# A change to a kernel

A Trainium2 kernel in raw Bass. Each change is traced through the code before it is run; then its result is given, and at the end why.

## The inputs

From the reference program:

~~~python
D_MODEL = 1024
BATCH = 1
SEQ = 256
DEPTH = 2
HEAD_DIM = 64
MOBA_HEADS = 8
SB_HEADS = 8
MOBA_WIDTH = MOBA_HEADS * HEAD_DIM
SB_WIDTH = SB_HEADS * HEAD_DIM
ATTN_IN = 3 * (MOBA_WIDTH + SB_WIDTH)
ATTN_OUT = MOBA_WIDTH + SB_WIDTH
MOBA_BLOCK = 256
MOBA_TOPK = 3
MOBA_Q_CHUNK = 32
SB_Q_BLOCK = 128
ROPE_THETA = 500000.0
ROPE_DIMS = HEAD_DIM // 4
GDN_HEADS = 8
GDN_HEAD_DIM = 128
GDN_WIDTH = GDN_HEADS * GDN_HEAD_DIM
GDN_IN = 4 * GDN_WIDTH + 2 * GDN_HEADS
GDN_CONV = 4
GDN_CHUNK = 64
FFN_HIDDEN = -(-8 * D_MODEL // (3 * 256)) * 256
N_EVEN = (DEPTH + 1) // 2
N_ODD = DEPTH // 2
EPS = 1e-6
CTX_LEN = 256
GRID_W = 64
D_FF = 2816
N_MOD = 9
D_MIX = 1024
F_GROUPS = 4
F_GROUP_DIM = 64
F_W = F_GROUPS * F_GROUP_DIM
CONV_HEADS = 4
CONV_HEAD_DIM = 64
CONV_W = CONV_HEADS * CONV_HEAD_DIM
CONV_K = 3
MLA_HEADS = 8
QK_NOPE = 64
QK_ROPE = 32
V_DIM = 64
Q_LORA = 384
KV_LORA = 256
MLA_OUT = MLA_HEADS * V_DIM
ROPE_BASE = 10000.0
AXIS_ROPE = QK_ROPE // 2
Q_BLOCK = 128
def setup_inputs(seed=0):
    out = dict(first_inputs(seed))
    for name, value in second_inputs(seed + 1).items():
        if name != "x":
            out[name + "_2"] = value
    return out
def setup_inputs(seed=0):
    import zlib
    import numpy as np
    out = dict(_drawn_inputs(seed))
    spreads = {}
    factors = {'norm_mix_g': 2.749,
     'gdn_norm_g': 4.95,
     'ctx_2': 3.817,
     'ffn1_norm_2': 8.0,
     'mix_norm_2': 5.676,
     'q_norm_2': 38.927,
     'kv_norm_2': 41.057,
     'ffn2_norm_2': 42.153,
     'final_norm_2': 8.129}
    for name, (base, spread) in spreads.items():
        noise = np.random.default_rng([zlib.crc32(name.encode()), seed]).standard_normal(out[name].shape)
        drawn = base * np.exp(spread * noise) if base else spread * noise
        out[name] = jnp.asarray(drawn.astype(out[name].dtype))
    for name, factor in factors.items():
        out[name] = (out[name] * factor).astype(out[name].dtype)
    return out
~~~

## The kernel

This version passes the check below. Parts that the changes do not touch are left out, as marked.

~~~python
from contextlib import ExitStack
import numpy as np
import concourse.bass as bass
from concourse import mybir
F32 = mybir.dt.float32
F32R = mybir.dt.float32r
I32 = mybir.dt.int32
ACT = mybir.ActivationFunctionType
ALU = mybir.AluOpType
AX_X = mybir.AxisListType.X
P = 128
D = 1024
KD = D // P
T = 256
NT = T // P
FFN = 2816
EPS = 1e-6
NEG = -1e30
HEADS = 8
DH = 64
SCALE = DH ** -0.5
GD = 128
MLA_QK = 96
# ... lines 24 to 31 left out
FIRST_UNITS = 4
FIRST = 4
HALF = 512
ADA_A, NORM_BANK = 4, 7
W = T + 2
EARLY = 3
# ... lines 38 to 43 stand in the diff
    dict(order=(8, 9, 10, 0, 1, 4, 6, 2, 5, 11, 12, 13, 7, 3), kv=9, kr=11, f=3, q_sums=6, kv_sums=12, q_rstd=7, kv_rstd=13,
         features=(7, 8), turn=12, rope=13, parts={8: (0, 2), 9: (2, 3)}, late=(3, 7)),
)
FFN_PARTS = ((0, 8), (8, 8), (16, 6))
def constants():
# ... lines 49 to 51 left out
    c["ident"] = (p == f) * 1.0
# ... lines 53 to 60 left out
    late = np.where(f <= p, 0.0, NEG)
# ... lines 62 to 66 left out
    swap = np.zeros((P, P))
# ... lines 68 to 101 left out
    at, cols = {}, []
    for name, a in c.items():
        at[name] = (sum(x.shape[1] for x in cols), a.shape[1])
# ... lines 105 to 114 left out
    at = {}
# ... lines 116 to 122 left out
    def __init__(self, kind, weight, kt, n, tokens, row0=0, offsets=None, stride=BODY * P, loads=None, **more):
        self.kind, self.weight, self.kt, self.n, self.tokens = kind, weight, kt, n, tokens
# ... lines 125 to 135 left out
    st = [("setup",), ("modulation", "first", 0, FIRST_UNITS)]
    def ffn(w_in, w_out, layer, tokens, norm, half=None, feeds=None, early=None):
# ... lines 138 to 159 left out
    for layer in range(2):
# ... lines 161 to 182 left out
WIDES = ((6, "attention", 6), (10, "attention", 7), (22, "delta", 7), (26, "delta", 7))
SECOND = 2 * 2 * MOD1
# ... lines 185 to 189 left out
    for unit0, count, first, last in HOSTS:
# ... lines 191 to 265 left out
def build(nc, dram, out, stages):
# ... lines 267 to 270 left out
    with ExitStack() as stack:
# ... lines 272 to 291 left out
        cond_wide = sb("cond_wide", [P, KD, 32])
        wide_rows = [nc.alloc_sbuf_tensor_at(name, [P, KD * 2 * W], F32, offset=int(h_at))
# ... lines 294 to 302 left out
        def at(name, kib, shape, dt=F32):
            offset = (base + 63) // 64 * 64 + int(kib * 1024)
            size = int(np.prod(shape[1:])) * 4
            assert offset + size <= limit, (name, offset + size - limit)
            return nc.alloc_sbuf_tensor_at(name, shape, dt, offset=offset)
# ... lines 308 to 312 left out
        normed = at("normed", 41.5, [P, 4, W])
        rstd_2 = at("rstd_2", 48, [P, 2, W])
        early_hi = at("early_hi", a_at, [P, KD, 2 * W], F32R)
        early_lo = at("early_lo", a_at + 16.125, [P, KD, 2 * W], F32R)
# ... lines 317 to 319 left out
        pos_i = at("pos_i", 56, [P, T], I32)
        ang = at("ang", 57, [P, 3, T])
        ada_first = at("ada_first", 22, [P, FIRST, FIRST_UNITS * HALF])
        y_out = at("y_out", 0, [P, 2, D])
# ... lines 324 to 335 stand in the diff
        qk_first = at("qk_first", 50.125, [P, 6, 2 * T])
        qk_last = at("qk_last", 36, [P, 2, 2 * T])
        inv_l = at("inv_l", 37, [P, 2, 4, P])
# ... lines 339 to 362 left out
        qh = at("qh", 0, [P, HEADS, 2 * T])
        kv = at("kv", 48, [P, HEADS, 2 * T])
        v_tok2 = at("v_tok2", 16, [P, 4, HEADS * DH])
        rot2 = at("rot2", 24, [P, 2, T])
# ... lines 367 to 369 left out
        ps = stack.enter_context(nc.psum_tensor("ps", [P, 8, 2 * T], F32))
        def rows_in(t, a, n):
            return t[:, a:a + KD * n].rearrange("p (k n) -> p k n", k=KD)
# ... lines 373 to 379 stand in the diff
        ident, ones = const("ident"), const("ones")
        s_in0 = sem("conditions_and_unit_matrices_loaded")
        s_in = sem("vectors_loaded")
# ... lines 383 to 400 left out
        s_wide = [sem(f"wide_rows_loaded_{k}") for k in range(2)]
# ... lines 402 to 419 left out
        def event(name):
            if name not in done:
                done[name] = sem(name)
            return done[name]
# ... lines 424 to 432 left out
        def link(eng, ins, who):
            steps[who][1] += 1
            ins.then_inc(steps[who][0], 1)
            eng.wait_ge(*steps[who])
# ... lines 437 to 447 left out
        def scaled_place(feeds, c):
# ... lines 449 to 452 left out
            return hi[:, :, c * W:c * W + W], lo[:, :, c * W:c * W + W]
        def blk(j, n=1):
            return proj[:, j * T:(j + n) * T]
        def wide_load(sp, n, k):
            i = KD * n + k
            if i >= 2:
                sp.wait_ge(event("modulation_rows_multiplied"), KD + i - 1)
# ... lines 460 to 467 stand in the diff
            pe.wait_ge(s_wide[i % 2], 32 * (i // 2 + 1))
# ... lines 469 to 476 stand in the diff
            act.wait_ge(event("modulation_rows_multiplied"), KD * (n + 2))
            nc.scalar.copy(ada_acc[:, 0], ps[:, WIDES[n][2], :]).then_inc(event("modulation_sums_copied"), 1)
        def wide_turned(pe, n):
            pe.wait_ge(event("modulation_sums_copied"), n + 2)
            for q in range(4):
                last = nc.tensor.transpose(ps[:, WIDES[n][2], q * P:(q + 1) * P], ada_acc[:, 0, q * P:(q + 1) * P], ident)
            last.then_inc(event("modulation_sums_turned"), 1)
        def wide_columns(dve, n):
            unit0, _, bank = WIDES[n]
            dve.wait_ge(event("modulation_sums_turned"), n + 2)
            turned = ps[:, bank, :].rearrange("p (q j r) -> p j q r", q=4, r=32)
            for j in range(0, 4, 2):
                u = unit0 + j
                for c in range(1 if u < SECOND else 2):
                    dst = mod1[:, 4 * u:4 * u + 8] if u < SECOND else mod2[:, c, 4 * (u - SECOND):4 * (u - SECOND) + 8]
                    last = nc.vector.tensor_copy(dst.rearrange("p (j q) -> p j q", q=4), turned[:, j:j + 2, :, 0 if u < SECOND else c + 1])
            last.then_inc(s_mod, 4)
        def rows_of(u):
# ... lines 495 to 520 stand in the diff
                    last = mm(bank[:, P:3 * P], q[r, P:T], k[r, :], start=True, stop=True)
                else:
                    mm(bank[:, 0:T], k[r, 0:P], q[r, :], start=True, stop=True)
                    last = mm(bank[:, T:3 * P], k[r, P:T], q[r, P:T], start=True, stop=True)
# ... lines 525 to 532 stand in the diff
                    for n in range(3):
                        last = tr(bank[:, n * P:(n + 1) * P], p[:, n * P:(n + 1) * P], ident)
                else:
                    mm(bank[:, 0:T], const("from"), p[:, 0:T], start=True, stop=False)
                    mm(bank[:, P:T], ones, p[:, T:3 * P], start=False, stop=True)
                    last = mm(bank[:, T:3 * P], const("from"), p[:, T:3 * P], start=True, stop=True)
# ... lines 539 to 546 stand in the diff
                bank = ps[r, 4 + (u // 2) % 2, :]
                w = pt[:, u % 2]
                mm(bank[:, 0:T], v_tok[:, 0, u * DH:(u + 1) * DH], w[:, 0:T], start=True, stop=False)
# ... lines 550 to 578 stand in the diff
                                         accum_out=stat[:, u, 5:6]).then_inc(event("exps"), 1)
                else:
                    link(act, nc.scalar.activation(p, s, ACT.Abs), "act")
                    link(act, nc.scalar.activation(p, p, ACT.Exp, scale=-1.0), "act")
                    nc.scalar.activation(p, p, ACT.Ln, bias=1.0).then_inc(event("exps"), 1)
            def out_weights(u):
                if u < 8:
                    act.wait_ge(event("middle"), u + 1)
                    nc.scalar.copy(pt[:, u % 2], ps[:, 2 + u % 2, 0:3 * P]).then_inc(event("weights_out"), 1)
# ... lines 588 to 619 stand in the diff
                    link(dve, V.tensor_reduce(stat[:, u, 1:2], s[:, P:3 * P], AX_X, ALU.max), "dve")
                    V.tensor_scalar(stat[:, u, 2:4], stat[:, u, 0:2], -1.0, None, ALU.mult).then_inc(event("scores_scaled"), 1)
                else:
# ... lines 623 to 629 stand in the diff
                    V.tensor_scalar(p[:, P:3 * P], p[:, P:3 * P], stat[:, u, 7:8], None, ALU.mult).then_inc(event("probs"), 1)
                else:
                    link(dve, V.scalar_tensor_tensor(out=p, in0=s, scalar=0.0, in1=p, op0=ALU.max, op1=ALU.add), "dve")
                    V.tensor_tensor(p, p, const("valid"), ALU.mult).then_inc(event("probs"), 1)
            def log_weights(u):
# ... lines 635 to 665 stand in the diff
        def delta_tensor(pe, st):
            mm, tr = nc.tensor.matmul, nc.tensor.transpose
            pe.wait_ge(s_evac, tiles_before(st))
            pe.wait_ge(s_mod, units_before(st))
# ... lines 670 to 788 left out
        def delta_squares(pool, lin):
            for j in range(8):
# ... lines 791 to 793 left out
                nc.gpsimd.tensor_tensor(sq[:, j % 2], blk(2 * j, 2), blk(2 * j, 2), ALU.mult).then_inc(event("qk_squared"), 1)
# ... lines 795 to 895 left out
        def delta_vector(dve, st, split):
# ... lines 897 to 912 left out
            def prepared(gr, s):
                dve.wait_ge(event("decays"), gr + 1)
                bank = lambda n: ps[:, 4 * s + n, :].rearrange("p (m n) -> p m n", m=4)
# ... lines 916 to 922 left out
            def merged(G, level, s):
                if level == 0:
                    dve.wait_ge(event("merge_bx"), G * 14 + s + 1)
                    V.tensor_tensor(inv_x[:, s], spread(ident, 4), ps[:, s, :].rearrange("p (m n) -> p m n", m=4), ALU.subtract)
                    V.tensor_tensor(inv_y[:, s], spread(ident, 4), inv_m[:, s], ALU.subtract).then_inc(event("merged"), 1)
# ... lines 928 to 930 left out
                v, bank = (inv_x, 2 + s) if level < 6 else (inv_y, 4 + s)
                V.tensor_tensor(v[:, s], v[:, s], ps[:, bank, :].rearrange("p (m n) -> p m n", m=4), ALU.subtract).then_inc(event("merged"), 1)
# ... lines 933 to 963 left out
            def gated(gr, s):
# ... lines 965 to 968 left out
                V.tensor_tensor(o_sq[:, s], o_sq[:, s], blk(24 + 2 * gr, 2), ALU.mult).then_inc(event("delta_gated"), 1)
# ... lines 970 to 993 left out
        def delta_gpsimd(pool, st):
            for G in range(2):
                for level in range(7):
                    for s in range(2):
# ... lines 998 to 1001 left out
                        nc.gpsimd.tensor_tensor(inv_m[:, s], inv_l[:, s], spread(const(f"merge{level}"), 4), ALU.mult).then_inc(event("merge_masked"), 1)
# ... lines 1003 to 1008 left out
        def mixer_step_tensor(pe, lin, t):
# ... lines 1010 to 1028 left out
            if t == at_["turn"]:
                pe.wait_ge(s_evac, g0 + at_["kr"] + 1)
                pe.wait_ge(event("latent_rstd"), 2 * layer + 1)
                mm(ps[:, 7, 0:T], const("swap2"), proj2[:, 13, 0:T], start=True, stop=True).then_inc(event("k_rotated"), 1)
# ... lines 1033 to 1041 left out
        def fourier_tokens(pe, layer, i):
            mm = nc.tensor.matmul
            pe.wait_ge(event("fourier_copied"), 4 * layer + 2 * (2 - layer))
            for k in range(NT):
# ... lines 1046 to 1054 stand in the diff
        def mixer_step_scalar(act, lin, t):
            layer = lin.weight[1]
            at_, n_s, g0 = MIXER_STEPS[layer], 2 - layer, lin.g0 - lin.more["first"]
            if t in latent_squares(layer):
# ... lines 1059 to 1073 left out
            for n, width, r, bank, count in sums:
                nc.scalar.activation(r[:, 0:n], r[:, 0:n], ACT.Exp, scale=-0.5).then_inc(event("latent_rstd"), 1)
            if t - 1 in at_["features"]:
                i = at_["features"].index(t - 1)
                act.wait_ge(event("fourier_features"), 4 * layer + i + 1)
                nc.scalar.copy(fm[:, i], ps[:, 4 + i % 2, :].rearrange("p (t n) -> p t n", t=NT)).then_inc(event("fourier_copied"), 1)
            for k in range(*at_["parts"].get(t, (0, 0))):
                latent_hi(act, layer, k)
        def latent_hi(act, layer, k):
            _, dst, c = latent_parts(2 - layer)[k]
            n = 10 * layer + k
            act.wait_ge(event("latent_scaled"), n + 1)
            nc.scalar.copy(lat_hi[:, dst, cols(c)], tmp[:, n % 4]).then_inc(event("latent_hi"), 1)
# ... lines 1087 to 1092 stand in the diff
                nc.scalar.copy(hi[:, 2 + f, 0:n_s * T], cv[:, f, 0:n_s * T]).then_inc(event("conv_hi"), 1)
            conv_out(0)
            for i in range(2 * n_s):
                act.wait_ge(event("fourier_done"), 4 * layer + i + 1)
                nc.scalar.copy(hi[:, i % 2, cols(i // 2)], ps[:, 4 + i, 0:T]).then_inc(event("mixed_hi"), 1)
# ... lines 1098 to 1100 left out
        def latent_scaled(dve, layer, k):
            n_s = 2 - layer
            block_, dst, c = latent_parts(n_s)[k]
            q = dst < 3
            dve.wait_ge(event("latent_rstd"), 2 * layer + (1 if q else 2))
            g = vec_at["q_norm_2"] + 3 * layer + dst if q else vec_at["kv_norm_2"] + 2 * layer + dst - 3
            nc.vector.scalar_tensor_tensor(out=tmp[:, (10 * layer + k) % 4], in0=proj2[:, block_, cols(c)], scalar=vec[:, g:g + 1],
                                           in1=(ssq if q else rstd)[:, cols(c)], op0=ALU.mult, op1=ALU.mult).then_inc(event("latent_scaled"), 1)
        def latent_lo(dve, layer, k):
            _, dst, c = latent_parts(2 - layer)[k]
            n = 10 * layer + k
            dve.wait_ge(event("latent_hi"), n + 1)
            nc.vector.tensor_tensor(lat_lo[:, dst, cols(c)], tmp[:, n % 4], lat_hi[:, dst, cols(c)].bitcast(F32), ALU.subtract).then_inc(event("lat_written"), 1)
# ... lines 1114 to 1128 left out
        def mixer_step_vector(dve, lin, t):
# ... lines 1130 to 1133 left out
            if t == 2:
                dve.wait_ge(event("latents_squared"), 5 * layer + 2)
                V.tensor_tensor(ssq[:, 0:n], sq[:, 0, 0:n], sq[:, 1, 0:n], ALU.add).then_inc(event("latents_added"), 1)
            if t == 3:
                dve.wait_ge(event("latents_squared"), 5 * layer + 3)
                dve.wait_ge(event("latents_added"), 3 * layer + 1)
                V.tensor_tensor(ssq[:, 0:n], ssq[:, 0:n], sq[:, 0, 0:n], ALU.add).then_inc(event("latents_added"), 1)
            if t == at_["kv"] + 2:
                dve.wait_ge(event("latents_squared"), 5 * layer + 5)
                V.tensor_tensor(rstd[:], sq[:, 0, :], sq[:, 1, :], ALU.add).then_inc(event("latents_added"), 1)
# ... lines 1144 to 1149 left out
            if t == at_["rope"]:
                dve.wait_ge(event("k_rotated"), layer + 1)
                link(dve, V.tensor_tensor(tmp2[:], ps[:, 7, 0:T], const("sin2"), ALU.mult), "dve")
                link(dve, V.tensor_tensor(proj2[:, 13, 0:T], proj2[:, 13, 0:T], const("cos2"), ALU.mult), "dve")
                V.tensor_tensor(proj2[:, 13, 0:T], proj2[:, 13, 0:T], tmp2[:], ALU.add).then_inc(event("k_roped"), 1)
# ... lines 1155 to 1161 left out
                dve.wait_ge(s_evac, g0 + t)
                convolved_rows(dve, layer, 1)
        def mixer_vector(dve, st):
            V = nc.vector
# ... lines 1166 to 1172 stand in the diff
                return V.tensor_tensor(lo[:, 2 + f, 0:n_s * T], cv[:, f, 0:n_s * T], hi[:, 2 + f, 0:n_s * T].bitcast(F32), ALU.subtract)
            conv_lo(0)
            for i in range(2 * n_s):
                dve.wait_ge(event("mixed_hi"), 4 * layer + i + 1)
# ... lines 1177 to 1179 left out
        def mla_units(st):
            units = [(h, 0, 0, 2 * T) for h in range(HEADS)]
            return units + ([(h, T, T, T) for h in range(HEADS)] if st[1] == 0 else [])
        def mla_base(st):
            return 0 if st[1] == 0 else 16
        def rotate_query(pe, lin, h):
            L = lin.weight[1]
            pe.wait_ge(s_evac, lin.g0 + h + 1)
            if h == 0:
                pe.wait_ge(event("mixed_lo"), L + 1)
            if h >= 2:
                pe.wait_ge(event("q_roped"), 8 * L + h - 1)
            nc.tensor.matmul(ps[:, 6 + h % 2, 0:T], const("swap2")[0:MLA_QK], qh[0:MLA_QK, h, 0:T], start=True, stop=True).then_inc(event("q_rotated"), 1)
        def turn_values(pe, lin, h):
            L = lin.weight[1]
            pe.wait_ge(s_evac, lin.g0 + h + 1)
            if h >= 2:
                pe.wait_ge(event("v_tok2_written"), 8 * L + h - 1)
            for t in range(4):
                last = nc.tensor.transpose(ps[:, 4 + h % 2, t * P:(t + 1) * P], kv[:, h, t * P:(t + 1) * P], ident)
            last.then_inc(event("v2_turned"), 1)
        def values_taken(act, L, h):
            act.wait_ge(event("v2_turned"), 8 * L + h + 1)
# ... lines 1203 to 1224 stand in the diff
            units, b0, L = mla_units(st), mla_base(st), mixer_base(st)
            h, q0, k0, nk = units[i]
            if i < 2:
                pe.wait_ge(event("q_roped"), 8 * L + 8)
# ... lines 1229 to 1231 left out
            if i < HEADS:
                pe.wait_ge(event("keys_whole"), 8 * L + h + 1)
            for t in range(NT):
                last = nc.tensor.matmul(ps[:, score_bank(st, i, t), 0:nk], qh[0:MLA_QK, h, q0 + t * P:q0 + (t + 1) * P], kv[0:MLA_QK, h, k0:k0 + nk],
# ... lines 1236 to 1240 left out
        def mla_tensor(pe, st, tile):
            mm, tr = nc.tensor.matmul, nc.tensor.transpose
            units, b0, L = mla_units(st), mla_base(st), mixer_base(st)
# ... lines 1244 to 1248 left out
            def middle(i):
                _, _, _, nk = units[i]
                pe.wait_ge(event("mla_probs"), b0 + i + 1)
                if i == 0:
                    pe.wait_ge(event("v_tok2_written"), 8 * L + 8)
# ... lines 1254 to 1288 left out
        def mla_scalar(act, st):
            units, b0, L = mla_units(st), mla_base(st), mixer_base(st)
# ... lines 1291 to 1303 left out
            for i in range(1, n + 2):
                if i < n:
                    exps(i)
                if i >= 3 and i % 2:
                    b = (i - 3) // 2
                    act.wait_ge(event("mla_pair"), b0 // 2 + b + 1)
                    nc.scalar.copy(mixed_rows(st)[0][:, 4 + b % 4, cols(b // 4)], ps[:, 6 + b % 2, 0:T]).then_inc(event("mla_hi"), 1)
                if i < n + 1:
                    nk = units[i - 1][3]
                    act.wait_ge(event("mla_turned"), b0 + i)
                    nc.scalar.copy(pt2[:, (i - 1) % 3, 0:nk // P, 0:P], ps[:, 4, 0:nk].rearrange("p (k n) -> p k n", n=P)).then_inc(event("mla_copied_act"), 1)
# ... lines 1315 to 1352 left out
        def _(sp):
            head = const_at["upto"][0]
            sp.dma_start(consts[:, 0:head], dram["constants"][:, 0:head]).then_inc(s_in0, 16)
            def first_rows(k):
                if k >= FIRST:
                    sp.wait_ge(event("modulation_rows_multiplied"), k - FIRST + 1)
                src = dram["ada_w"][0][k * P:(k + 1) * P, 0:FIRST_UNITS * HALF]
                sp.dma_start(ada_first[:, k % FIRST], src).then_inc(s_first[k % FIRST], 16)
            def load_table(n):
                a, b = (head + (table.shape[1] - head) * (n + i) // 8 for i in range(2))
                sp.dma_start(consts[:, a:b], dram["constants"][:, a:b]).then_inc(s_rest, 16)
            def load_small():
                sp.dma_start(pos_i[:], dram["positions"].to_broadcast([P, T])).then_inc(s_pos, 16)
                sp.dma_start(heads_c[:, 0, :], dram["gdn_a_log"].to_broadcast([P, HEADS])).then_inc(s_rest, 16)
                sp.dma_start(heads_c[:, 1, :], dram["gdn_dt_bias"].to_broadcast([P, HEADS])).then_inc(s_rest, 16)
            def load(lin, j):
                g = lin.g0 + j
                slot = g % RING
                if g >= RING:
                    sp.wait_ge(s_lo, g - RING + 1)
                rows = w_rows(lin)
                dst = raw[:, slot, 0:lin.kt * P].rearrange("p (k n) -> p k n", k=lin.kt)
                for to, col, n in lin.pieces(j):
                    sp.dma_start(dst[:, :, to:to + n], rows[:, :, col:col + n]).then_inc(s_raw[slot], 16)
# ... lines 1377 to 1382 left out
            def unit_pair(unit, k):
# ... lines 1384 to 1386 left out
                if used > 0:
                    sp.wait_ge(s_ada_use, used)
                sp.dma_start(ada_raw[:, k % 2], w[:, 2 * k:2 * k + 2, col:col + HALF]).then_inc(s_ada_in[k % 2], 16)
# ... lines 1390 to 1395 left out
            for i, st in enumerate(stages):
# ... lines 1397 to 1400 left out
                elif st[0] == "modulation":
                    for k in range(2):
                        first_rows(k)
                    sp.dma_start(x_in[:], dram["x"][0].rearrange("(t p) d -> p t d", p=P)).then_inc(s_xin, 16)
                    sp.dma_start(ctx_in[:], dram["ctx_2"][0].rearrange("(t p) d -> p t d", p=P)).then_inc(s_xin, 16)
                    for k in range(2, KD):
                        first_rows(k)
                elif st[0] in ("attention", "delta"):
# ... lines 1409 to 1414 left out
                    for n, k in wides[2:]:
                        wide_load(sp, n, k)
            rows = out[0].rearrange("(t p) d -> p t d", p=P)
            for half in range(2):
                sp.wait_ge(s_outc, half + 1)
                sp.wait_ge(event("output_scaled_2"), half + 1)
                cut = slice(half * D // 2, (half + 1) * D // 2)
                sp.dma_start(rows[:, :, cut], y_out[:, :, cut]).then_inc(s_out, 16)
            sp.wait_ge(s_out, 32)
        @block.gpsimd
        def _(pool):
            for st in stages:
# ... lines 1427 to 1434 stand in the diff
                        pool.wait_ge(s_sq, k + 1)
                        if k:
                            pool.wait_ge(event("input_squares_added"), k)
                            last = nc.gpsimd.tensor_tensor(ssq[:], ssq[:], sq[:, k % 2, :], ALU.add)
# ... lines 1439 to 1446 left out
        def _(pe):
            mm, tr = nc.tensor.matmul, nc.tensor.transpose
            def tile(lin, j, h_waits, part=None):
# ... lines 1450 to 1454 left out
                src = lin.more.get("source", "h")
# ... lines 1456 to 1517 left out
            def waits(lin):
                src = lin.more.get("source", "h")
# ... lines 1520 to 1560 left out
            for st in stages:
                if isinstance(st, Linear):
                    linear(st)
                elif st[0] == "setup":
                    pe.wait_ge(s_in0, 16 * (1 + len(VECTOR_TILES[0])))
                    tr(ps[:, 0, 0:P], vec_in[:, 0, :], ident).then_inc(s_vecT, 1)
# ... lines 1567 to 1641 left out
        def _(act):
            A = nc.scalar.activation
            def split(lin, j):
# ... lines 1645 to 1649 left out
                nc.scalar.copy(w_hi[:, slot, 0:n], raw[:, slot, 0:n]).then_inc(s_hi, 1)
            def convolved(lin, j):
                act.wait_ge(event("conv_done"), j + 1)
                A(proj[:, j * T:(j + 1) * T], y_conv[:, j % 2], ACT.Silu).then_inc(s_silu, 1)
            def epilogue(lin, j):
# ... lines 1655 to 1657 left out
                if lin.kind == "swiglu":
# ... lines 1659 to 1671 left out
                    else:
# ... lines 1673 to 1679 left out
                        nc.scalar.copy(a_hi[:, j // 2, a0:a0 + n], a_f[:, (j // 2) % 2, 0:n]).then_inc(s_ahi, 1)
                elif lin.kind == "query":
                    act.wait_ge(s_evac, lin.g0)
                    act.wait_ge(event("conv_mixed"), 2 * lin.weight[1] + 2)
                    act.wait_ge(s_tile, g + 1)
                    nc.scalar.copy(qh[0:MLA_QK, j, 0:n], ps[0:MLA_QK, slot, 0:n]).then_inc(s_evac, 1)
                elif lin.kind == "project":
                    act.wait_ge(s_tile, g + 1)
                    nc.scalar.copy(proj[:, j * T:(j + 1) * T], ps[:, slot, 0:n]).then_inc(s_evac, 1)
# ... lines 1689 to 1711 left out
            for st in stages:
                if isinstance(st, Linear):
                    for j in range(st.n):
                        nxt = tile_of(st.g0 + j + AHEAD + 1)
                        if nxt and not held(st, nxt):
                            split(*nxt)
                        epilogue(st, j)
                        if st.kind in ("delta_in", "delta_gate", "delta_ab"):
# ... lines 1720 to 1728 stand in the diff
                        for m in late:
                            k, c = norm_parts(norm, st)[m]
                            i = norm[4]["subs"] + m
                            act.wait_ge(s_nt, i + 1)
                            A(h_hi[:, k, cols(c)], tmp[:, i % 4], ACT.Identity, bias=coef[:, c, 1, k:k + 1]).then_inc(s_nhi, 1)
                        if st.g0 + j == 20:
                            act.wait_ge(s_ang, 1)
                            A(rope[:, 1, :], ang[:, 0, :], ACT.Sin).then_inc(s_rope, 1)
                            A(rope[:, 0, :], ang[:, 1, :], ACT.Sin, scale=-1.0, bias=const("half_pi")).then_inc(s_rope, 1)
                elif st[0] == "setup":
                    act.wait_ge(s_zero, 1)
                    for t, rows in enumerate(VECTOR_TILES):
                        r = 0
                        for name, k in rows:
                            if name.startswith("b_mod_2"):
                                layer = 1 if name.endswith("'") else 0
                                src = dram["b_mod_2"][layer:layer + 1]
                            else:
                                src = dram[name]
# ... lines 1748 to 1758 left out
                    for k in range(KD):
                        act.wait_ge(s_xT, k + 1)
                        nc.scalar.copy(x[:, k, :], ps[:, X_BANKS[k % 4], :]).then_inc(s_xcopy, 1)
# ... lines 1762 to 1765 left out
                elif st[0] == "modulation":
# ... lines 1767 to 1771 left out
                    nc.scalar.copy(ada_acc[:, 0], ps[:, ADA_A, :]).then_inc(event("modulation_sums_copied"), 1)
# ... lines 1773 to 1826 left out
        def _(dve):
# ... lines 1828 to 1852 left out
            def ada_sum(unit):
                dve.wait_ge(s_ada_T, row_unit[unit] + 1)
                for c in range(1 if unit < SECOND else 2):
                    dst = mod1[:, 4 * unit:4 * unit + 4] if unit < SECOND else mod2[:, c, 4 * (unit - SECOND):4 * (unit - SECOND) + 4]
# ... lines 1857 to 1888 left out
            def epilogue(lin, j):
                g, slot = split_slot(lin, j)
                n = lin.tokens
                bank = ps[:, slot, 0:n]
# ... lines 1893 to 1916 left out
                if half is not None:
# ... lines 1918 to 1934 left out
                    if kind in ("delta_ab", "delta_gate"):
                        dve.wait_ge(s_evac, g + 1)
                        V.tensor_scalar(blk(32 if kind == "delta_ab" else 24 + j), z[:, 0:T], z[:, T:T + 1], None, ALU.add).then_inc(event("gate_blocks"), 1)
# ... lines 1938 to 1943 left out
                if kind == "swiglu":
# ... lines 1945 to 1947 left out
                    if j % 2:
                        dve.wait_ge(s_tile, g + 1)
                        dve.wait_ge(s_silu, lin.silu0 + pair + 1)
                        V.tensor_tensor(a_f[:, pair % 2, 0:n], silu_g[:, pair % 2, 0:n], bank, ALU.mult).then_inc(s_evac, 1 if lin.more["early"] and pair == 1 else 2)
# ... lines 1952 to 1965 left out
                elif kind == "mixer_in":
                    V.tensor_copy(proj2[:, mixer_block(lin, j), 0:n], bank).then_inc(s_evac, 1)
                elif kind == "key_value":
                    V.tensor_copy(kv[:, j, 0:n], bank).then_inc(s_evac, 1)
# ... lines 1970 to 2020 left out
            def norm_lo(norm, lin, m):
# ... lines 2022 to 2024 left out
                V.scalar_tensor_tensor(out=normed_rows(norm)[1][:, k, cols(c)], in0=tmp[:, i % 4], scalar=coef[:, c, 1, k:k + 1],
                                       in1=normed_rows(norm)[0][:, k, cols(c)].bitcast(F32), op0=ALU.add, op1=ALU.subtract).then_inc(s_h, 1)
# ... lines 2027 to 2044 left out
            for st in stages:
                if isinstance(st, Linear):
# ... lines 2047 to 2053 left out
                    for j in range(st.n):
# ... lines 2055 to 2059 left out
                        for unit, k in pairs_at.get(st.g0 + j, ()):
                            ada_rows(unit, k)
                        if st.g0 + j == 16:
                            angles()
                        if st.kind in ("delta_in", "delta_gate", "delta_ab"):
# ... lines 2065 to 2084 stand in the diff
                        norm, late = late_parts(st, j)
                        for m in late:
                            norm_part(norm, st, m)
                        for m in late:
# ... lines 2089 to 2160 left out
def kernel(**inputs):
# ... lines 2162 to 2166 left out
    dram = {name: nc.dram_tensor(f"in_{name}", list(a.shape), mybir.dt.from_np(a.dtype), kind="ExternalInput").ap()
# ... lines 2168 to 2172 left out
~~~

## The check

Each version is built for the chip and then run in the instruction-level simulator with its race detector on. The run must end, and the outputs must be finite and agree with the reference within bounds. A version can fail by a data race, a semaphore race, a deadlock, NaN or inf, wrong values, a read of memory that it has not written, or a refusal by the build. The simulator fills memory that was never written with NaN and refuses most reads of bytes that still belong to an earlier tile.

## Change 1, to the kernel above

~~~diff
--- before.py
+++ after.py
@@ -38,6 +38,8 @@
 HOST_MARGIN = 6
 LN_EXP = "natural_log_exp_and_others"
 SUMS_AFTER = 0
+ROPE_ORDER = (0, 4, 1, 5, 2, 6, 3, 7)
+WIDES_FIRST = 2
 MIXER_STEPS = (
     dict(order=(8, 9, 10, 11, 12, 13, 0, 1, 4, 6, 2, 5, 7, 3), kv=3, kr=5, f=6, q_sums=6, kv_sums=6, q_rstd=7, kv_rstd=7,
          features=(7, 8, 9, 10), turn=8, rope=9, parts={8: (0, 2), 9: (2, 4), 10: (4, 6), 11: (6, 8), 12: (8, 10)}),
@@ -324,12 +326,12 @@
         proj = at("proj", 0, [P, 33 * T])
         rope = at("rope", 60, [P, 2, T])
         v_tok = at("v_tok", 33, [P, NT, D])
-        sc = at("sc", 41, [P, 2, 3 * P])
-        scn = at("scn", 44, [P, 2, 3 * P])
-        pr = at("pr", 47, [P, 2, 3 * P])
-        pt = at("pt", 50, [P, 2, 3 * P])
-        rot = at("rot", 53, [P, 2, T])
-        stat = at("stat", 55, [P, 16, 8])
+        sc = at("sc", 41, [P, 3, 3 * P])
+        scn = at("scn", 45.5, [P, 2, 3 * P])
+        pr = at("pr", 48.5, [P, 3, 3 * P])
+        pt = at("pt", 53, [P, 2, 3 * P])
+        rot = at("rot", 56, [P, 2, T])
+        stat = at("stat", 58, [P, 16, 8])
         y_conv = at("y_conv", 33, [P, 2, T])
         gates = at("gates", 35, [P, 8, 2, HEADS])
         z_conv = at("z_conv", 45.75, [P, 2, T])
@@ -373,7 +375,7 @@
         h_hi, h_lo = (rows_in(t, 0, 2 * T) for t in h_rows)
         h_both = [rows_in(t, 0, 2 * W) for t in h_rows]
         h_one = [[rows_in(t, i * KD * W, W) for t in h_rows] for i in range(2)]
-        wide_one = [rows_in(t, KD * W, W) for t in wide_rows]
+        wide_one = [t[:, KD * W:KD * W + 4 * HALF] for t in wide_rows]
         def const(name, k=None):
             a, n = const_at[name]
             return consts[:, a:a + n] if k is None else consts[:, a + k * T:a + (k + 1) * T]
@@ -460,8 +462,7 @@
             for j in range(2):
                 name, layer, col = modulation_rows(WIDES[n][0] + 2 * j)
                 src = dram[name][layer][k * P:(k + 1) * P, col:col + 2 * HALF]
-                dst = wide_one[i % 2][:, KD // 2 * j:KD // 2 * (j + 1), 0:T]
-                sp.dma_start(dst, src.rearrange("p (a n) -> p a n", a=KD // 2)).then_inc(s_wide[i % 2], 16)
+                sp.dma_start(wide_one[i % 2][:, 2 * HALF * j:2 * HALF * (j + 1)], src).then_inc(s_wide[i % 2], 16)
         def wide_products(pe, n, k):
             i = KD * n + k
             bank = WIDES[n][2]
@@ -469,8 +470,8 @@
             if k == 0 and any(w[2] == bank for w in WIDES[:n]):
                 pe.wait_ge(s_mod, 4 + max(w[0] for w in WIDES[:n] if w[2] == bank))
             for j in range(4):
-                last = nc.tensor.matmul(ps[32 * j:32 * j + 32, bank, :].rearrange("p (a n) -> p a n", a=2), cond_wide[:, k, :],
-                                        wide_one[i % 2][:, 2 * j:2 * j + 2, 0:T], start=(k == 0), stop=(k == KD - 1))
+                last = nc.tensor.matmul(ps[32 * j:32 * j + 32, bank, :], cond_wide[:, k, :],
+                                        wide_one[i % 2][:, HALF * j:HALF * (j + 1)], start=(k == 0), stop=(k == KD - 1))
             last.then_inc(event("modulation_rows_multiplied"), 1)
         def wide_copied(act, n):
             act.wait_ge(s_mod, WIDES[n][0])
@@ -495,26 +496,31 @@
             r = (u % 2) * DH
             q = u // 2 if u < 8 else 12 + (u - 8) // 2
             return slice(r, r + DH), q, q + 4
+        def wide_end(n):
+            return KD * n + KD - 1 - WIDES_FIRST
         def attention_tensor(pe, st):
             mm, tr = nc.tensor.matmul, nc.tensor.transpose
+            wide_products(pe, 0, 0)
             pe.wait_ge(s_evac, tiles_before(st))
             pe.wait_ge(s_mod, units_before(st))
             pe.wait_ge(s_rope, 2)
-            for j in range(4):
-                mm(ps[:, j, :], const("swap"), blk(2 * j, 2), start=True, stop=True).then_inc(event("rotated"), 1)
-            for m in range(4):
+            for n, j in enumerate((0, 4, 2, 6)):
+                mm(ps[:, 2 + n, :], const("swap"), blk(j, 2), start=True, stop=True).then_inc(event("rotated"), 1)
+            def turn_token_values(m):
+                if m:
+                    pe.wait_ge(event("v_tok_written"), m)
                 for i in range(2):
                     v = (8 if m < 2 else 20) + 2 * (m % 2) + i
                     for t in range(NT):
-                        last = tr(ps[:, 4 + m, (2 * i + t) * P:(2 * i + t + 1) * P], proj[:, v * T + t * P:v * T + (t + 1) * P], ident)
+                        last = tr(ps[:, 7, (2 * i + t) * P:(2 * i + t + 1) * P], proj[:, v * T + t * P:v * T + (t + 1) * P], ident)
                 last.then_inc(event("values_turned"), 1)
             def scores(u):
                 r, q, k = rows_of(u)
                 q, k = blk(q), blk(k)
                 bank = ps[:, u % 2, :]
-                if u < 2:
-                    pe.wait_ge(event("roped"), 8)
-                else:
+                if u < 8:
+                    pe.wait_ge(event("roped"), 2 * (u // 2) + 2)
+                if u >= 2:
                     pe.wait_ge(event("scores_scaled"), u - 1)
                 if u < 8:
                     mm(bank[:, 0:P], q[r, 0:P], k[r, 0:P], start=True, stop=True)
@@ -525,8 +531,10 @@
                 last.then_inc(event("scores"), 1)
             def middle(u):
                 bank = ps[:, 2 + u % 2, :]
-                p = pr[:, u % 2]
+                p = pr[:, u % 3]
                 pe.wait_ge(event("probs"), u + 1)
+                if u < 2:
+                    pe.wait_ge(event("roped"), 4)
                 if u >= 2:
                     pe.wait_ge(event("weights_out"), u - 1)
                 if u < 8:
@@ -539,8 +547,10 @@
                 last.then_inc(event("middle"), 1)
             def values(u):
                 pe.wait_ge(event("weights_out"), u + 1)
+                if u % 4 == 0:
+                    pe.wait_ge(event("v_tok_written"), u // 4 + 1)
                 if u == 0:
-                    pe.wait_ge(event("v_tok_written"), 4)
+                    pe.wait_ge(event("roped"), 8)
                 if u % 2 == 0 and u >= 4:
                     pe.wait_ge(s_h, st[1] + u // 2 - 1)
                 r = slice((u % 2) * DH, (u % 2 + 1) * DH)
@@ -550,29 +560,35 @@
                 last = mm(bank[:, P:T], v_tok[:, 1, u * DH:(u + 1) * DH], w[:, T:3 * P], start=False, stop=True)
                 if u % 2:
                     last.then_inc(event("pair_attended"), 1)
+            turn_token_values(0)
+            wide_products(pe, 0, 1)
             scores(0)
-            for i in range(18):
+            for i in range(19):
+                if i >= 3:
+                    values(i - 3)
                 if i + 1 < 16:
                     scores(i + 1)
+                if 1 <= i < 4:
+                    turn_token_values(i)
                 if 1 <= i < 17:
                     middle(i - 1)
-                    if i == 1:
+                n, k = divmod(WIDES_FIRST + i, KD)
+                if n < 2:
+                    if n and k == 0:
                         pe.wait_ge(event("v_tok_written"), 4)
-                    wide_products(pe, (i - 1) // KD, (i - 1) % KD)
-                if i >= 2:
-                    values(i - 2)
-                if i == KD + 2:
-                    wide_turned(pe, 0)
-            wide_turned(pe, 1)
+                    wide_products(pe, n, k)
+                for n in range(2):
+                    if i == wide_end(n) + 2:
+                        wide_turned(pe, n)
         def attention_scalar(act, st):
             act.preload_act_table_set(LN_EXP)
-            for m in range(4):
+            def token_values_taken(m):
                 act.wait_ge(event("values_turned"), m + 1)
                 dst = v_tok[:, :, 2 * m * P:(2 * m + 2) * P].rearrange("p t (i n) -> p i t n", i=2)
-                nc.scalar.copy(dst, ps[:, 4 + m, :].rearrange("p (i t n) -> p i t n", i=2, t=NT)).then_inc(event("v_tok_written"), 1)
+                nc.scalar.copy(dst, ps[:, 7, :].rearrange("p (i t n) -> p i t n", i=2, t=NT)).then_inc(event("v_tok_written"), 1)
             def exps(u):
                 act.wait_ge(event("scores_scaled"), u + 1)
-                s, p = sc[:, u % 2], pr[:, u % 2]
+                s, p = sc[:, u % 3], pr[:, u % 3]
                 if u < 8:
                     nc.scalar.activation(p[:, 0:P], s[:, 0:P], ACT.Exp, bias=stat[:, u, 2:3], accum_out=stat[:, u, 4:5])
                     nc.scalar.activation(p[:, P:3 * P], s[:, P:3 * P], ACT.Exp, bias=stat[:, u, 3:4],
@@ -588,32 +604,39 @@
                 else:
                     act.wait_ge(event("log_weights"), u - 7)
                     nc.scalar.activation(pt[:, u % 2], scn[:, u % 2], ACT.Exp).then_inc(event("weights_out"), 1)
-            for i in range(18):
+            token_values_taken(0)
+            for i in range(19):
                 if i < 16:
                     exps(i)
-                if 1 <= i < 17:
-                    out_weights(i - 1)
-                if i >= 3 and i % 2:
-                    b = (i - 3) // 2
+                if 1 <= i < 4:
+                    token_values_taken(i)
+                if 2 <= i < 18:
+                    out_weights(i - 2)
+                if i >= 4 and i % 2 == 0:
+                    b = (i - 4) // 2
                     act.wait_ge(event("pair_attended"), b + 1)
                     nc.scalar.copy(h_one[0][0][:, b, 0:T], ps[:, 4 + b % 2, 0:T]).then_inc(event("att_hi"), 1)
-                if i == KD + 1:
-                    wide_copied(act, 0)
-            wide_copied(act, 1)
+                for n in range(2):
+                    if i == wide_end(n) + 1:
+                        wide_copied(act, n)
         def attention_vector(dve, st):
             V = nc.vector
-            for j in range(8):
-                dve.wait_ge(event("rotated"), j // 2 + 1)
-                link(dve, V.tensor_tensor(rot[:, j % 2], ps[:, j // 2, (j % 2) * T:(j % 2 + 1) * T], rope[:, 1, :], ALU.mult), "dve")
-                dve.wait_ge(event("rope_cos_part"), j + 1)
-                V.tensor_tensor(blk(j), blk(j), rot[:, j % 2], ALU.add).then_inc(event("roped"), 1)
+            def roped(n):
+                j = ROPE_ORDER[n]
+                bank = 2 + (0, 2, 1, 3)[j // 2]
+                dve.wait_ge(event("rotated"), bank - 1)
+                if n >= 2:
+                    dve.wait_ge(event("roped"), n - 1)
+                link(dve, V.tensor_tensor(rot[:, n % 2], ps[:, bank, (j % 2) * T:(j % 2 + 1) * T], rope[:, 1, :], ALU.mult), "dve")
+                dve.wait_ge(event("rope_cos_part"), n + 1)
+                V.tensor_tensor(blk(j), blk(j), rot[:, n % 2], ALU.add).then_inc(event("roped"), 1)
             def front(u):
                 dve.wait_ge(event("scores"), u + 1)
-                if u >= 2:
-                    dve.wait_ge(event("probs"), u - 1)
-                if u >= 10:
-                    dve.wait_ge(event("sb_masked"), u - 9)
-                s, bank = sc[:, u % 2], ps[:, u % 2, 0:3 * P]
+                if u >= 3:
+                    dve.wait_ge(event("probs"), u - 2)
+                if u >= 11:
+                    dve.wait_ge(event("sb_masked"), u - 10)
+                s, bank = sc[:, u % 3], ps[:, u % 2, 0:3 * P]
                 if u < 8:
                     link(dve, V.scalar_tensor_tensor(out=s, in0=bank, scalar=SCALE, in1=const("causal"), op0=ALU.mult, op1=ALU.add), "dve")
                     V.tensor_reduce(stat[:, u, 0:1], s[:, 0:P], AX_X, ALU.max)
@@ -623,7 +646,7 @@
                     V.tensor_scalar(s, bank, SCALE, None, ALU.mult).then_inc(event("scores_scaled"), 1)
             def probabilities(u):
                 dve.wait_ge(event("exps"), u + 1)
-                s, p = sc[:, u % 2], pr[:, u % 2]
+                s, p = sc[:, u % 3], pr[:, u % 3]
                 if u < 8:
                     link(dve, V.reciprocal(stat[:, u, 6:8], stat[:, u, 4:6]), "dve")
                     V.tensor_scalar(p[:, 0:P], p[:, 0:P], stat[:, u, 6:7], None, ALU.mult)
@@ -635,31 +658,36 @@
                 dve.wait_ge(event("middle"), u + 1)
                 dve.wait_ge(event("sb_masked"), u - 7)
                 V.tensor_tensor(scn[:, u % 2], scn[:, u % 2], ps[:, 2 + u % 2, 0:3 * P], ALU.subtract).then_inc(event("log_weights"), 1)
+            roped(0)
+            roped(1)
             front(0)
-            for i in range(18):
+            for i in range(19):
+                if i < 3:
+                    roped(2 * i + 2)
+                    roped(2 * i + 3)
                 if 1 <= i < 17:
                     probabilities(i - 1)
                 if i + 1 < 16:
                     front(i + 1)
                 if 8 <= i - 1 < 16:
                     log_weights(i - 1)
-                if i >= 3 and i % 2:
-                    b = (i - 3) // 2
+                if i >= 4 and i % 2 == 0:
+                    b = (i - 4) // 2
                     dve.wait_ge(event("att_hi"), b + 1)
                     V.tensor_tensor(h_one[0][1][:, b, 0:T], ps[:, 4 + b % 2, 0:T], h_one[0][0][:, b, 0:T].bitcast(F32), ALU.subtract).then_inc(s_h, 1)
-                if i == KD + 3:
-                    wide_columns(dve, 0)
-            wide_columns(dve, 1)
+                for n in range(2):
+                    if i == wide_end(n) + 3:
+                        wide_columns(dve, n)
         def attention_gpsimd(pool, st):
             pool.wait_ge(s_rope, 2)
-            for j in range(8):
-                pool.wait_ge(event("rotated"), j // 2 + 1)
+            for j in ROPE_ORDER:
+                pool.wait_ge(event("rotated"), (1, 3, 2, 4)[j // 2])
                 nc.gpsimd.tensor_tensor(blk(j), blk(j), rope[:, 0, :], ALU.mult).then_inc(event("rope_cos_part"), 1)
             for u in range(8, 16):
                 pool.wait_ge(event("scores_scaled"), u + 1)
                 if u >= 10:
                     pool.wait_ge(event("weights_out"), u - 1)
-                nc.gpsimd.tensor_tensor(scn[:, u % 2], sc[:, u % 2], const("invalid"), ALU.add).then_inc(event("sb_masked"), 1)
+                nc.gpsimd.tensor_tensor(scn[:, u % 2], sc[:, u % 3], const("invalid"), ALU.add).then_inc(event("sb_masked"), 1)
         def head_t(kind, h, c=None):
             b = blk(8 * kind + h)
             return b if c is None else b[:, c * P:(c + 1) * P]
@@ -1046,9 +1074,6 @@
                 mm(ps[:, 4 + i, 0:T], fm[:, i, k, 0:P], const("dft_cos", k), start=(k == 0), stop=False)
                 last = mm(ps[:, 4 + i, 0:T], fm[:, i, k, P:T], const("dft_sin", k), start=False, stop=(k == NT - 1))
             last.then_inc(event("fourier_done"), 1)
-        def late_latents(lin, j):
-            a, b = MIXER_STEPS[lin.weight[1]].get("late", (0, 0))
-            return range(min(a + j, b), min(a + j + 1, b))
         def latent_squares(layer):
             kv0 = MIXER_STEPS[layer]["kv"]
             return (0, 1, 2, kv0, kv0 + 1)
@@ -1087,6 +1112,8 @@
         def mixer_scalar(act, st):
             layer, n_s = st[1], 2 - st[1]
             hi = mixed_rows(st)[0]
+            for k in range(*MIXER_STEPS[layer].get("late", (0, 0))):
+                latent_hi(act, layer, k)
             act.wait_ge(s_tile, tiles_before(st))
             def conv_out(f):
                 act.wait_ge(event("conv_mixed"), 2 * layer + f + 1)
@@ -1166,7 +1193,12 @@
             layer, n_s = st[1], 2 - st[1]
             hi, lo = mixed_rows(st)
             dve.wait_ge(s_evac, tiles_before(st))
+            late = range(*MIXER_STEPS[layer].get("late", (0, 0)))
+            for k in late:
+                latent_scaled(dve, layer, k)
             conv_gated(layer, 1)
+            for k in late:
+                latent_lo(dve, layer, k)
             dve.wait_ge(event("conv_mixed"), 2 * layer + 2)
             def conv_lo(f):
                 dve.wait_ge(event("conv_hi"), 2 * layer + f + 1)
@@ -1203,22 +1235,14 @@
             v = ps[:, 4 + h % 2, :].rearrange("p (t n) -> p t n", t=4)[:, :, DH:P]
             nc.scalar.copy(v_tok2[:, :, h * DH:(h + 1) * DH], v).then_inc(event("v_tok2_written"), 1)
             nc.scalar.copy(kv[DH:MLA_QK, h, :], proj2[DH:MLA_QK, 13, :]).then_inc(event("keys_whole"), 1)
-        def query_sin_part(dve, L, h):
-            r = slice(DH, MLA_QK)
-            dve.wait_ge(event("q_rotated"), 8 * L + h + 1)
-            nc.vector.tensor_tensor(rot2[r, h % 2], ps[r, 6 + h % 2, 0:T], const("sin2")[r], ALU.mult).then_inc(event("q_sin_part"), 1)
-        def query_cos_parts(pool, L):
-            r = slice(DH, MLA_QK)
-            for h in range(HEADS):
-                q = qh[r, h, 0:T]
-                pool.wait_ge(event("q_rotated"), 8 * L + h + 1)
-                nc.gpsimd.tensor_tensor(q, q, const("cos2")[r], ALU.mult).then_inc(event("q_cos_part"), 1)
         def query_roped(dve, L, h):
+            V = nc.vector
             r = slice(DH, MLA_QK)
             q = qh[r, h, 0:T]
-            dve.wait_ge(event("q_sin_part"), 8 * L + h + 1)
-            dve.wait_ge(event("q_cos_part"), 8 * L + h + 1)
-            nc.vector.tensor_tensor(q, q, rot2[r, h % 2], ALU.add).then_inc(event("q_roped"), 1)
+            dve.wait_ge(event("q_rotated"), 8 * L + h + 1)
+            V.tensor_tensor(rot2[r, h % 2], ps[r, 6 + h % 2, 0:T], const("sin2")[r], ALU.mult)
+            link(dve, V.tensor_tensor(q, q, const("cos2")[r], ALU.mult), "dve")
+            V.tensor_tensor(q, q, rot2[r, h % 2], ALU.add).then_inc(event("q_roped"), 1)
         def score_bank(st, i, t):
             return (tiles_before(st) + 2 * (i % 2) + t) % RING
         def mla_scores(pe, st, i):
@@ -1427,8 +1451,6 @@
                 if isinstance(st, Linear):
                     if st.kind == "delta_in":
                         delta_squares(pool, st)
-                    if st.kind == "query":
-                        query_cos_parts(pool, st.weight[1])
                     continue
                 if st[0] == "setup":
                     for k in range(KD):
@@ -1720,9 +1742,6 @@
                             delta_step_scalar(act, st, j)
                         if st.kind == "mixer_in":
                             mixer_step_scalar(act, st, st.more["first"] + j)
-                        if st.kind == "query":
-                            for k in late_latents(st, j):
-                                latent_hi(act, st.weight[1], k)
                         if st.kind == "key_value" and j >= 3:
                             values_taken(act, st.weight[1], j - 3)
                         norm, late = late_parts(st, j)
@@ -2065,20 +2084,10 @@
                             delta_step_vector(dve, st, j)
                         if st.kind == "mixer_in":
                             mixer_step_vector(dve, st, st.more["first"] + j)
-                        if st.kind == "query":
-                            for k in late_latents(st, j):
-                                latent_scaled(dve, st.weight[1], k)
-                            if j >= 1:
-                                for k in late_latents(st, j - 1):
-                                    latent_lo(dve, st.weight[1], k)
-                            if j >= 3:
-                                query_sin_part(dve, st.weight[1], j - 3)
-                            if j >= 4:
-                                query_roped(dve, st.weight[1], j - 4)
-                        if st.kind == "key_value" and j < 4:
-                            if j < 3:
-                                query_sin_part(dve, st.weight[1], HEADS - 3 + j)
-                            query_roped(dve, st.weight[1], HEADS - 4 + j)
+                        if st.kind == "query" and j >= 3:
+                            query_roped(dve, st.weight[1], j - 3)
+                        if st.kind == "key_value" and j < 3:
+                            query_roped(dve, st.weight[1], HEADS - 3 + j)
                         if st.kind == "key_value" and j == HEADS - 1:
                             mla_maxima(dve, stages[stages.index(st) + 1], 0)
                         epilogue(st, j)
~~~

### Trace

1. Hunks in order.
   - Constants: `ROPE_ORDER`, `WIDES_FIRST = 2`.
   - SBUF: `sc` and `pr` go from 2 to 3 slots; `scn`, `pr`, `pt`, `rot`, `stat` move.
   - `wide_one` becomes a flat 2048-column view; its load and matmuls follow.
   - Attention PE: first wide product hoisted, rotations in banks 2-5, value transposes all in bank 7, new waits, values three steps late, 19 trips.
   - Attention ACT, DVE, GpSimd: same re-pipelining, `u % 3`, rope order.
   - Mixer: late latents move from the query linear into `mixer_scalar`/`mixer_vector`.
   - Query rope: the cosine product moves from GpSimd to DVE; its two helpers go.

2. SBUF layout. A slot of 3*128 fp32 is 1.5 KiB. `sc` 41-45.5, `scn` 45.5-48.5, `pr` 48.5-53, `pt` 53-56, `rot` 56-58, `stat` 58-58.5, `rope` 60-62: no overlap among them. `rot` and `stat` now cover `pos_i` (56-57) and `ang` (57-60). Can they be overwritten while ACT still takes Sin of `ang`? DVE writes `rot` after `rotated`; PE issues those matmuls after `pe.wait_ge(s_rope, 2)`, which both Sin ops raise on completion. `stat` is written later still. Closed. Lines 317 to 319 are left out.

3. `wide_one`. It spans columns 2064 to 4112 of 4128. Load j writes 1024*j to 1024*(j+1); product j reads 512*j to 512*(j+1). The four products cover exactly what two loads wrote. `h_one[0]` ends at 2064, so attended rows stay clear. Slot reuse: load i waits `KD + i - 1`, meaning product i-2 is complete. Delta uses the same functions. Closed.

4. Hoisted `wide_products(pe, 0, 0)`. It writes bank 6 before the `s_evac` and `s_mod` waits. Is bank 6 still being read? `fourier_tokens` writes banks 4-7 while ring tiles are live, which points to ring banks 0-3. `ADA_A, NORM_BANK = 4, 7` names no bank 6. Whether a hosted unit's transpose uses bank 6 stands in lines left out, as does where loads 0 and 1 are issued. Nothing printed shows a conflict.

5. Rope. PE order (0,4,2,6) puts blocks 0-1 in bank 2, 4-5 in 3, 2-3 in 4, 6-7 in 5. DVE's `2 + (0, 2, 1, 3)[j // 2]` gives 2, 4, 3, 5 for pairs 0, 1, 2, 3, and its wait `bank - 1` gives 1, 3, 2, 4. GpSimd's tuple is identical, and its order matches `n + 1`. Scores of heads 0,1 need blocks 0 and 4, finished at `roped` 2; heads 6,7 need 3 and 7, at 8. `2 * (u // 2) + 2` gives 2 and 8. `rot[n % 2]` is rewritten only after `roped >= n - 1`, so the add of n-2 is complete.

6. PSUM handovers. `middle(0)` and `middle(1)` take banks 2 and 3 after `roped` 4; n=0,2 read bank 2 and n=1,3 bank 3, so all four reads are finished. `values(0)` takes bank 4 after `roped` 8, covering banks 4 and 5. Bank 7: transpose m waits `v_tok_written >= m`, the ACT copy of m-1. The second wide starts in bank 7 at i=6 (2+6=8, k=0) after `v_tok_written` 4. Heads 0-3 need m=0, and `u // 4 + 1` follows that through u=12 needing 4. The bank-by-bank guarding the Trainium skill's PSUM page asks for is present.

7. Three slots. `front(u)` rewrites `sc[u % 3]`, last used by u-3: `probs >= u-2` covers DVE and ACT readers, and `sb_masked >= u-10` covers GpSimd from u=11 (count 1 is u=8). `exps(u)` rewrites `pr[u % 3]` without a direct PE wait. Can `middle(u-3)` still read it? ACT's previous trip ran `out_weights(u-3)`, which waits on `middle`, or for u-3 >= 8 on `log_weights`, itself behind `middle`. At u=3, `out_weights(0)` ran in trip 2. Closed. `pt[u % 2]`: `out_weights(u)` needs `middle(u)`; PE runs `values(u-2)` just before it in the same trip, and the skill's TensorE page has matmuls complete in program order.

8. Deadlock, first trips. PE: `scores(0)`, `scores(1)` need `roped` 2, issued by DVE before `front(0)`. PE i=1: `scores(2)` needs `roped` 4 (DVE trip 0) and `scores_scaled` 1; `turn(1)` needs ACT's copy 0, made before its loop; `middle(0)` needs `probs` 1. PE i=3: `values(0)` needs `weights_out` 1, given by ACT i=2 after `exps(2)` and copy 2, whose transpose PE issued at i=2. It also needs `roped` 8, DVE i=2. All producers lie earlier.

9. Middle and last trips. At i=10 `front(11)` needs the mask of u=8, long issued. `values(4)` at i=7 needs the DVE result of pair 0, made at i=4. Pair 7: `values(15)` at PE i=18, ACT and DVE b=(18-4)/2=7 in trip 18. All eight pairs are emitted.

10. Wide ends. `wide_end` is 5 and 13: the last product at i=5 makes 16 = KD*2, ACT copies at 6, PE turns at 7, DVE columns at 8. For n=1: 13, 14, 15, 16, with 24 = KD*3. `ada_acc` is reused at ACT trip 14 behind `s_mod` 10, raised by DVE trip 8. No cycle.

11. Late latents, layer 1, k=3..6. Slots (10+k)%4 are 1, 2, 3, 0, so four scaled parts sit together without collision. ACT's `latent_hi` waits `latent_scaled`; DVE scales before anything that needs those copies, then `latent_lo` waits `latent_hi`. `kv_rstd=13` lies in the last mixer step, ahead of this stage on ACT. Could `conv_gated(layer, 1)`, now between scale and low part, touch `tmp`? Its body is left out; the printed convolution lines use `cv`. Counts remain in order 11 to 17, and `lat_written` is only raised sooner.

12. `query_roped`. The sine product into `rot2` is not linked; the linked cosine product follows, then the add reads both. The skill's VectorE page says one intervening DVE op removes the stale read, and here that op is also awaited. The in-place cosine write follows `q_rotated`, so PE has read `q`. Heads 0-4 run at query j=3..7, heads 5-7 at key_value j=0..2: eight in all. Operands all start at partition 64. PE's wait on `q_roped` is met no later in the program than before. The removed GpSimd events have no remaining printed waiter.

13. Weighing. No counted wait fails and every moved bank or slot has a closing line. The riskiest new access is product 0 into bank 6 ahead of `s_evac`; the printed bank constants and the ring banks argue for it being free, though lines left out could contradict that. Next is `pr`'s reuse, closed by `out_weights(u-3)`. The forecast is a pass.

Verdict before the run: it passes the check (chance of passing: 80 in 100).

### Result

The version passed the check. It also gave the right result on a Trainium2 chip.

## Why change 1 passed

A near version deadlocked:

~~~text
DeadlockException: Deadlock detected!
simulate(): machine quiescent with 19 timeline(s) still parked — deadlock:
  Core 0: PE waits for ACT, ACT waits for PE.
  Core 0: PE is stuck at I-2644 (EventSemaphore, just before kernel.py:558): v_tok_written (Sem166) is 3 and must be >= 4. ACT I-18541 (TensorCopy, kernel.py:587) would
~~~

From that version to this one:

~~~diff
--- before.py
+++ after.py
@@ -548,6 +548,7 @@
             def values(u):
                 pe.wait_ge(event("weights_out"), u + 1)
+                if u % 4 == 0:
+                    pe.wait_ge(event("v_tok_written"), u // 4 + 1)
                 if u == 0:
-                    pe.wait_ge(event("v_tok_written"), 4)
                     pe.wait_ge(event("roped"), 8)
                 if u % 2 == 0 and u >= 4:
~~~

The tightest point is PE trip 3. The loop issues `values(i - 3)` before `turn_token_values(i)`, so `values(0)` stands ahead of the fourth value transpose on the same queue. All four transposes share bank 7, and each copy must wait for its own transpose. When `values(0)` waits, copies m=0, 1 and 2 can finish, but copy 3 cannot.

The line that keeps it right is `pe.wait_ge(event("v_tok_written"), u // 4 + 1)`. At u=0 it asks for 1, which `token_values_taken(0)` gives before the ACT loop. Copy m=0 fills columns 0 to 255 of `v_tok`, heads 0 to 3, exactly what u=0 to 3 read. The count rises to 2, 3 and 4 at u=4, 8 and 12, PE trips 7, 11 and 15, after the last transpose.

The near version asked for 4 at u=0. Its message shows it: "v_tok_written (Sem166) is 3 and must be >= 4", with PE waiting for ACT and ACT for PE. ACT's named copy would supply the fourth count, but its transpose lies behind the waiting PE instruction. The rule comes from the code's order and the message: a wait must not need work queued later on the same engine.

The trace in hindsight. Step 6 gave the deciding count: `u // 4 + 1`, with heads 0-3 needing only m=0. It used that for data coverage. Step 8 listed `weights_out` and `roped` for `values(0)` but did not set its `v_tok_written` count against `turn_token_values(3)`, issued after it in trip 3. That is the cycle the near run met, so the closure was incomplete there.

Step 13 ranked product 0 into bank 6 as riskiest. Step 4 rested on left-out lines for it, and step 11 on the unprinted body of `conv_gated`. The pass with the race detector settles both doubts for the simulator. The separate chip run gave the right result.

To carry over. When a re-pipelined loop moves a producer's input, such as a transpose, into the same engine's trips as the consumer, compare each wait's count with what that engine has already issued at that trip, in the order of the statements within the trip.
